# A change to a kernel

A Trainium2 kernel in Tile. Each change is traced through the code before it is run; then its result is given, and at the end why.

## The inputs

From the reference program:

~~~python
D_MODEL = 1024
BATCH = 1
SEQ = 512
DEPTH = 1
DEC_BATCH = 8
DEC_SEQ = 8
PAST_LEN = 1024
PAGE_SIZE = 128
CHUNK = 128
A_WIDTH = D_MODEL
A_GROUPS = 8
A_GDIM = A_WIDTH // A_GROUPS
N_HEADS = 16
HEAD_DIM = 64
N_KV_HEADS = 4
Q_PER_KV = N_HEADS // N_KV_HEADS
WINDOW = 128
N_BUCKETS = 32
MAX_DISTANCE = 128
D_FF = -(-8 * D_MODEL // (3 * 256)) * 256
DEEPNORM_ALPHA = (2 * DEPTH) ** 0.25
DEEPNORM_BETA = (8 * DEPTH) ** -0.25
LN_EPS = 1e-5
NEG_INF = -1e30
O_U = 0
O_V = O_U + A_WIDTH
O_Q = O_V + A_WIDTH
O_K = O_Q + N_HEADS * HEAD_DIM
O_VV = O_K + N_KV_HEADS * HEAD_DIM
O_G = O_VV + N_KV_HEADS * HEAD_DIM
IN_WIDTH = O_G + 2 * D_MODEL
kernel_name = "hybrid_gmlp_swa_sink_decoder_step"
_drawn_inputs = setup_inputs
def setup_inputs(seed: int = 0) -> dict:
    key = jax.random.key(seed)
    ks = jax.random.split(key, 24)
    f32 = jnp.float32
    nrm = lambda k, shp, sc: jax.random.normal(k, shp, f32) * sc
    return {
        "x_prompt": nrm(ks[0], (BATCH, SEQ, D_MODEL), 1.0),
        "x_sample": nrm(ks[1], (DEC_BATCH, DEC_SEQ, D_MODEL), 1.0),
        "cache_swa_k": nrm(ks[2], (DEPTH, DEC_BATCH, WINDOW, N_KV_HEADS, HEAD_DIM), 1.0),
        "cache_swa_v": nrm(ks[3], (DEPTH, DEC_BATCH, WINDOW, N_KV_HEADS, HEAD_DIM), 1.0),
        "rel_bias": nrm(ks[4], (N_BUCKETS, N_HEADS), 0.5),
        "w_in": nrm(ks[5], (DEPTH, D_MODEL, IN_WIDTH), D_MODEL ** -0.5),
        "ln_v_g": 1.0 + nrm(ks[6], (DEPTH, A_WIDTH), 0.05),
        "ln_v_b": nrm(ks[7], (DEPTH, A_WIDTH), 0.02),
        "w_s": nrm(ks[8], (DEPTH, A_GROUPS, CHUNK, CHUNK), CHUNK ** -0.5),
        "b_s": 1.0 + nrm(ks[9], (DEPTH, A_GROUPS, CHUNK), 0.1),
        "sinks": nrm(ks[10], (DEPTH, N_HEADS), 0.5),
        "w_pa": nrm(ks[11], (DEPTH, A_WIDTH, D_MODEL), A_WIDTH ** -0.5),
        "w_pb": nrm(ks[12], (DEPTH, N_HEADS * HEAD_DIM, D_MODEL), (N_HEADS * HEAD_DIM) ** -0.5),
        "w_o": nrm(ks[13], (DEPTH, D_MODEL, D_MODEL), DEEPNORM_BETA * D_MODEL ** -0.5),
        "ln1_g": 1.0 + nrm(ks[14], (DEPTH, D_MODEL), 0.05),
        "ln1_b": nrm(ks[15], (DEPTH, D_MODEL), 0.02),
        "w_gate": nrm(ks[16], (DEPTH, D_MODEL, D_FF), D_MODEL ** -0.5),
        "w_up": nrm(ks[17], (DEPTH, D_MODEL, D_FF), D_MODEL ** -0.5),
        "w_down": nrm(ks[18], (DEPTH, D_FF, D_MODEL), DEEPNORM_BETA * D_FF ** -0.5),
        "ln2_g": 1.0 + nrm(ks[19], (DEPTH, D_MODEL), 0.05),
        "ln2_b": nrm(ks[20], (DEPTH, D_MODEL), 0.02),
    }
def setup_inputs(seed=0):
    import zlib
    import numpy as np
    out = dict(_drawn_inputs(seed))
    spreads = {}
    factors = {'ln_v_b': 2.873,
     'b_s': 3.162,
     'sinks': 27.002,
     'ln1_b': 2.772,
     'ln2_b': 2.951,
     'rel_bias': 3.268}
    for name, (base, spread) in spreads.items():
        noise = np.random.default_rng([zlib.crc32(name.encode()), seed]).standard_normal(out[name].shape)
        drawn = base * np.exp(spread * noise) if base else spread * noise
        out[name] = __import__('jax').numpy.asarray(drawn.astype(out[name].dtype))
    for name, factor in factors.items():
        out[name] = (out[name] * factor).astype(out[name].dtype)
    return out
~~~

## The kernel

This version passes the check below. Parts that the changes do not touch are left out, as marked.

~~~python
import math
from contextlib import ExitStack
import numpy as np
import concourse.bacc as bacc
import concourse.bass as bass
import concourse.tile as tile
from concourse import mybir
from concourse.bass_utils import run_bass_kernel_spmd
F32 = mybir.dt.float32
F32R = mybir.dt.float32r
I32 = mybir.dt.int32
AF = mybir.ActivationFunctionType
ALU = mybir.AluOpType
AX = mybir.AxisListType
P = 128
D = 1024
KC = D // P
NP = 512
NS = 64
NT = NP + NS
HB = NT // 2
NB = NP // P
H = 16
HD = 64
G = 4
DB = 8
DS = 8
W = 128
SK = W + DS
DFF = 2816
FC = DFF // P
# ... lines 32 to 34 left out
NBKT = 32
# ... lines 36 to 38 left out
    half = NBKT // 2
# ... lines 40 to 52 left out
    col = W + np.arange(DS * SK)
# ... lines 54 to 58 left out
HALVES = ((0, 0, HB), (1, HB, NT))
EARLY = ((0, 0, 2 * P), (1, 2 * P, NT))
class Builder:
    def __init__(self, ctx, tc, I, O):
        self.tc, self.nc, self.I, self.O = tc, tc.nc, I, O
        pool = lambda name, bufs, **k: ctx.enter_context(tc.tile_pool(name=name, bufs=bufs, **k))
        self.pk = pool("pk", 1)
        self.px = pool("px", 1)
        self.pc = pool("pc", 22)
        self.pr = pool("pr", 5)
        self.ps_ = pool("psg", 4)
        self.pt = pool("pt", 2)
        self.praw = pool("praw", 3)
        self.phi = pool("phi", 4)
        self.plo = pool("plo", 4)
# ... lines 74 to 79 stand in the diff
        return self.pr.tile([P] + shape, dt, tag="r", name=name)
    def SG(self, name):
        return self.ps_.tile([P, NT], F32, tag="sg", name=name)
    def PS(self, name):
        return self.pp.tile([P, 2, 512], F32, tag="ps", name=name)
    def bank(self, name):
        return self.pb.tile([P, 512], F32, tag="b", name=name)
    def ST(self, n, name):
        return self.pst.tile([P, n], F32, tag=name, name=name)
    def split(self, hi, lo, src):
        self.nc.scalar.copy(out=hi, in_=src)
        return self.nc.vector.tensor_tensor(out=lo, in0=src, in1=hi.bitcast(F32), op=ALU.subtract)
    def fetch(self, n, parts=1):
        while len(self.raws) <= min(n, self.I["wall"].shape[0] - 1):
            i = len(self.raws)
            raw = self.praw.tile([P, 1024], F32, tag="raw", name=f"raw{i}")
            for w in range(parts):
                s = slice(w * 1024 // parts, (w + 1) * 1024 // parts)
                self.nc.sync.dma_start(out=raw[:, s], in_=self.I["wall"][i][:, s])
            self.raws.append(raw)
    def convert(self, n, parts=1, roomy=()):
        while len(self.pieces) <= min(n, self.I["wall"].shape[0] - 1):
            i = len(self.pieces)
            self.fetch(i + 2)
            if i in roomy:
                hi, lo = (self.C([1024], F32R, f"{x}{i}") for x in ("hi", "lo"))
            else:
                hi = self.phi.tile([P, 1024], F32R, tag="hi", name=f"hi{i}")
                lo = self.plo.tile([P, 1024], F32R, tag="lo", name=f"lo{i}")
            for w in range(parts):
                s = slice(w * 1024 // parts, (w + 1) * 1024 // parts)
                self.last_split = self.split(hi[:, s], lo[:, s], self.raws[i][:, s])
            self.pieces.append((hi, lo))
    def unit(self, a, parts=1, ahead=1):
        n = self.unit_no
        self.unit_no += 1
        self.convert(n + ahead, parts)
        f = lambda t: t.rearrange("p (a b) -> p a b", a=a)
        return tuple(f(t) for t in self.pieces[n])
    def weight_group(self):
# ... lines 120 to 130 stand in the diff
            k = len(ops)
            hi = self.phi.tile([P, 1024], F32R, tag="hi", name=f"ghi{n}_{k}")
            lo = self.plo.tile([P, 1024], F32R, tag="lo", name=f"glo{n}_{k}")
            self.last_split = self.split(hi[:, :w], lo[:, :w], src[:, :w])
            for i, x in enumerate(names):
                ops[x] = tuple(q(y, i).rearrange("p (c m) -> p c m", c=4) for y in (hi, lo))
        sub = lambda e, out, x, y: e.tensor_tensor(out=out, in0=x, in1=y, op=ALU.subtract)
        def sums():
# ... lines 139 to 153 stand in the diff
            xh, xl = act(c)
            on = {} if first else {"skip_group_check": True}
            self.mm(out, wh[:, c], xh, first and c == 0, False, **on)
            self.mm(out, wh[:, c], xl, False, False, **on)
            self.mm(out, wl[:, c], xh, False, last and c == 3, **on)
    def mm(self, out, l, r, start, stop, **more):
        self.last_mm = self.nc.tensor.matmul(out, l, r, start=start, stop=stop, **more)
    def fm(self, ps, u, act, blocks=HALVES, ks=range(KC)):
        wh, wl = u
        for k in ks:
            xh, xl = act(k)
            for w, xs in ((wh, (xh, xl)), (wl, (xh,))):
                for b, t0, t1 in blocks:
                    for i, x in enumerate(xs):
                        self.mm(
                            (ps[b] if isinstance(ps, list) else ps[:, b])[:, : t1 - t0], w[:, k, :], x[:, t0:t1],
                            k == 0 and w is wh and i == 0, k == KC - 1 and w is wl,
                        )
    def tm(self, out, act, wh, wl, t, first, last):
        xh, xl, xs = act
        if t < NB:
            s = slice(t * P, (t + 1) * P)
            self.mm(out, xh[:, s], wh, first, False)
            self.mm(out, xh[:, s], wl, False, False)
            self.mm(out, xl[:, s], wh, False, last)
        else:
            self.mm(out, xs, wh, first, False)
            self.mm(out, xs, wl, False, last)
# ... lines 182 to 184 left out
    def stats(self, st, z, n, half):
        if half == 0:
            st = self.pst.tile([P, 12], F32, tag="lnst", name="lnst", bufs=6)
        self.nc.vector.bn_stats(
            out=st[:n, 6 * half : 6 * half + 6], in_=z[:n, 512 * half : 512 * half + 512])
        return st
    def layer_norm(self, st, z, n, g, b):
        nc = self.nc
        mv = self.ST(2, "lnmv")
        r = self.ST(1, "lnr")
        nc.vector.bn_aggr(out=mv[:n], in_=st[:n].rearrange("p (a b) -> p a b", a=2))
        self.rstd(mv, r, n)
        nc.vector.scalar_tensor_tensor(
            out=z[:n], in0=z[:n], scalar=mv[:n, 0:1], in1=g[:n], op0=ALU.subtract, op1=ALU.mult)
        nc.vector.scalar_tensor_tensor(
            out=z[:n], in0=z[:n], scalar=r[:n], in1=b[:n], op0=ALU.mult, op1=ALU.add)
    def bcast(self, dst, src):
        self.nc.sync.dma_start(out=dst, in_=src.to_broadcast([P, src.shape[-1]]))
    def build(self):
        psum = lambda name, bufs: self.tc.tile_pool(
            name=name, bufs=bufs, space=bass.MemoryType.PSUM, reuse_waits="tile")
# ... lines 206 to 217 stand in the diff
        nc = self.nc
        self.ident = self.pk.tile([P, P], F32, name="ident")
        ones = self.SG("ones")
        nc.gpsimd.memset(ones[:, :P], 1.0)
        nc.vector.memset(ones[:, P : P + 1], 1.0)
        nc.scalar.copy(out=ones[:, P + 1 : P + 2], in_=ones[:, P : P + 1])
        nc.gpsimd.affine_select(
            out=self.ident[:], in_=ones[:, :P], pattern=[[1, P]], compare_op=ALU.is_equal,
# ... lines 226 to 231 left out
        ps = self.bank("warm")
        for _ in range(10):
            self.mm(ps, z[:, :P], z[:], True, True)
    def load_x(self):
        nc, xT = self.nc, self.I["xT"]
# ... lines 237 to 239 left out
        self.fetch(0, parts=2)
# ... lines 241 to 247 left out
    def xact(self, k):
        return self.X[:, k, :NT], self.X[:, k, NT:]
# ... lines 250 to 301 left out
        nc.scalar.copy(out=self.kraw[:, c, :], in_=ps[:, 1, HB - 192 : HB])
# ... lines 303 to 322 left out
    def values(self, between):
# ... lines 324 to 328 left out
        for t in range(NB + 1):
# ... lines 330 to 332 left out
            for k in range(KC):
                wh, wl = (w[:, k % 4, :] for w in u[k // 4])
# ... lines 335 to 344 left out
            else:
                nc.scalar.copy(out=vout[:NS, 256:512], in_=o[NS:])
                nc.vector.tensor_tensor(
                    out=self.avS[:NS], in0=o[:NS], in1=vout[:NS, 256:512], op=ALU.add)
                self.new_rows("swa_v_sample", self.avS)
    def new_rows(self, name, rows):
        o = self.O[name]
        for b in range(DB):
            self.nc.sync.dma_start(out=o[b, W - DS :], in_=rows[DS * b : DS * b + DS])
# ... lines 354 to 365 stand in the diff
        nc = self.nc
        q0 = n * P
        sc = self.PS(f"sc{g}_{n}")
        for r in range(4):
            q = self.qs[2 * g + r // 2][:, r % 2, q0 : q0 + P]
            s = slice(q0 - P if n else 0, q0 + P if n else 2 * P)
            o = sc[:, r // 2, 256 * (r % 2) : 256 * (r % 2) + 256]
            self.mm(o, q, self.kt[g][:, 0, s], True, False)
            self.mm(o, q, self.kt[g][:, 1, s], False, True)
# ... lines 375 to 387 left out
        st = self.ST(16, "att")
        nm, rs, es, rec = (st[:, 4 * i : 4 * i + 4] for i in range(4))
        nc.vector.tensor_reduce(out=nm, in_=sel, axis=AX.X, op=ALU.max, negate=True)
        sg = self.sinks[:, 4 * g : 4 * g + 4]
# ... lines 392 to 405 left out
        po = self.bank(f"pT{g}_{n}")
# ... lines 407 to 409 left out
        pt = self.R([2, 512], F32R, f"pt{g}_{n}")
# ... lines 411 to 423 left out
        po = self.bank(f"po{g}_{n}")
# ... lines 425 to 429 left out
        nc.scalar.copy(out=bot[:HD, :512], in_=po[HD:])
# ... lines 431 to 451 left out
    def sample_scores(self, kc):
        nc = self.nc
        S = self.C([DB, SK], F32, "samS")
# ... lines 455 to 466 left out
        st = self.ST(32, "satt")
# ... lines 468 to 474 left out
        nc.scalar.activation(out=es, in_=nm, func=AF.Exp, bias=self.sink_p[:, 0:1])
        nc.vector.tensor_tensor(out=rs, in0=rs, in1=es, op=ALU.add)
        nc.vector.reciprocal(out=rec, in_=rs)
        nc.vector.tensor_tensor(
            out=S[:], in0=S[:], in1=rec.unsqueeze(2).to_broadcast([P, DB, SK]), op=ALU.mult)
        return S
    def sample_turn(self, S):
        nc = self.nc
        f32c = lambda s, n: self.C(s, F32, n)
# ... lines 484 to 505 stand in the diff
            for b in range(DB):
                self.mm(o[:, b], vc[b // 4][:, b % 4, HD * g : HD * g + HD], pT[:, b, 32 * g : 32 * g + 32],
                        False, b == DB - 1)
        for g, o in enumerate(outs):
            for r in range(4):
                i = r % 2
                dst = self.yB[g][HD * i : HD * i + HD, r // 2, NP:].rearrange("p (b t) -> p b t", b=DB)
                src = o.rearrange("p b (r t) -> p b r t", r=4)[:, :, r]
# ... lines 514 to 517 left out
    def projections_and_attention(self):
        nc = self.nc
        self.X = self.px.tile([P, KC, 2 * NT], F32R, tag="x", name="X")
        self.XS = self.C([KC, P], F32R, "XS")
        misc = self.misc = self.C([1152], F32, "misc")
        self.kraw = misc[:, :384].rearrange("p (c t) -> p c t", c=2)
        self.Z = self.C([G, 4, 32], F32, "Z")
        self.kt, self.qs, self.u, self.T = [], {}, [], []
# ... lines 526 to 553 left out
        self.yB = []
# ... lines 555 to 560 left out
        for i, (g, n) in enumerate(blocks):
# ... lines 562 to 573 left out
            waiting = g, n, turned
# ... lines 575 to 582 left out
        S, vc = self.sample
        turned = self.sample_turn(S)
        self.sample_rest = lambda: self.sample_values(vc, *turned)
    def run(self, gen):
        for _ in gen:
            pass
    def column_tile(self, kind, c):
        ps = self.PS(f"ps{kind}{c}")
        u = self.unit(KC)
        self.fm(ps, u, self.xact, ks=range(7))
        yield
        self.fm(ps, u, self.xact, ks=range(7, KC))
# ... lines 595 to 604 left out
    def small_tables(self):
        nc, misc = self.nc, self.misc
        self.cmask = misc[:, 384:512].bitcast(I32)
        one = self.SG("one")
# ... lines 609 to 617 left out
        self.bcast(self.sinks, self.I["sinks"])
        nc.sync.dma_start(out=self.sink_p[:, 0:1], in_=self.I["sinks_p"])
        nc.gpsimd.tensor_scalar_mul(self.nsinks, self.sinks, -1.0)
        nc.gpsimd.tensor_scalar_mul(self.sink_p[:, 1:2], self.sink_p[:, 0:1], -1.0)
        m = one[:, 256:264]
        nc.gpsimd.affine_select(
            out=m, in_=one[:, :DB], pattern=[[-DS, DB]], compare_op=ALU.is_ge, fill=0.0, base=0,
            channel_multiplier=1)
# ... lines 626 to 637 stand in the diff
        lnb = self.C([D], F32, "lnvb")
        self.bcast(lng[:], self.I["ln_v_g"])
        self.bcast(lnb[:], self.I["ln_v_b"])
        ws = self.C([8, P], F32, "ws")
        nc.sync.dma_start(out=ws[:], in_=self.I["wsT"])
        nc.gpsimd.affine_select(
            out=ws[:], in_=ws[:], pattern=[[0, 8], [1, P]], compare_op=ALU.is_ge, fill=0.0, base=0,
# ... lines 645 to 651 stand in the diff
                out=wd[DS * b : DS * b + DS, :, DS * b : DS * b + DS], in_=self.I["wsT"][:DS, :, :DS])
        nc.gpsimd.affine_select(
            out=wd[:NS], in_=wd[:NS], pattern=[[0, 8], [1, NS]], compare_op=ALU.is_ge, fill=0.0, base=0,
# ... lines 655 to 753 stand in the diff
        nc.scalar.copy(out=t[:, :NT], in_=src[:])
        nc.vector.tensor_tensor(
            out=t[:, NT + NS :], in0=src[:, :NP], in1=t[:, :NP].bitcast(F32), op=ALU.subtract)
        nc.vector.tensor_tensor(
            out=t[:, NT : NT + NS], in0=src[:, NP:], in1=t[:, NP:NT].bitcast(F32), op=ALU.subtract)
        return t
    def tmact(self, t):
        return t[:, :NP], t[:, NT + NS :], t[:, NP : NP + 2 * NS]
    def residual(self, t, z, acc, s):
        nc = self.nc
        if t < NB:
            return nc.vector.scalar_tensor_tensor(
                out=z[:, s], in0=z[:, s], scalar=ALPHA, in1=acc, op0=ALU.mult, op1=ALU.add)
        else:
            low = self.SG("low")
            nc.scalar.copy(out=low[:NS, :512], in_=acc[NS:])
            nc.vector.scalar_tensor_tensor(
                out=z[:NS, s], in0=z[:NS, s], scalar=ALPHA, in1=low[:NS, :512], op0=ALU.mult, op1=ALU.add)
            return nc.vector.tensor_tensor(out=z[:NS, s], in0=z[:NS, s], in1=acc[:NS], op=ALU.add)
    def output_projection(self):
        nc = self.nc
        lng = self.C([D], F32, "ln1g")
        lnb = self.C([D], F32, "ln1b")
# ... lines 777 to 782 left out
        self.x1T = self.px.tile([P, KC, 2 * NT], F32R, tag="x", name="x1T")
        self.x1raw = [[self.C([4 * HB], F32, f"x1raw{a}{c}") for c in range(2)] for a in range(2)]
        acc = self.accumulators("o0")
        for n in range(4):
            wh, wl = self.unit(2, ahead=int(n < 3))
            for t in range(NB + 1):
                for i in range(2):
                    k = 2 * n + i
                    self.tm(acc[t], self.tmact(self.m[k]), wh[:, i], wl[:, i], t, k == 0, k == KC - 1)
        st = [None] * (NB + 1)
        rows = [P] * NB + [NS]
        for t in range(NB + 1):
            self.residual(t, z[t], acc[t], slice(0, 512))
            st[t] = self.stats(None, z[t], rows[t], 0)
        n = self.unit_no
        self.convert(n + 6, roomy=range(n, n + 4))
        us = [self.unit(2) for _ in range(4)]
# ... lines 800 to 807 stand in the diff
            for c in range(2):
                src = pt[c][:, : 4 * n].rearrange("p (k t) -> p k t", k=4)
                for a in range(2):
                    t0, t1 = max(t * P, a * HB), min(t * P + n, a * HB + HB)
                    if t0 < t1:
                        nc.scalar.copy(
                            out=self.x1raw[a][c].rearrange("p (k t) -> p k t", k=4)[:, :, t0 - a * HB : t1 - a * HB],
                            in_=src[:, :, t0 - t * P : t1 - t * P])
                hi = self.x1T[:, 4 * c : 4 * c + 4, t * P : t * P + n]
                lo = self.x1T[:, 4 * c : 4 * c + 4, NT + t * P : NT + t * P + n]
# ... lines 818 to 828 stand in the diff
                    self.layer_norm(st[n], z[n], rows[n], lng, lnb)
            if i in (2, 3):
                turn(order[i - 2])
        self.turn = turn
        self.x1 = z
    def ffn(self):
        nc = self.nc
# ... lines 836 to 842 stand in the diff
        turns = [(2, (spare[0], spare[3])), (NB, (spare[1][:, :256], spare[1][:, 256:])),
                 (3, (spare[0], spare[2]))]
        for i in range(4):
            self.fm(ps[i], us[i], act, blocks=EARLY[:1])
            if i < 3:
                self.turn(*turns[i])
        for i in range(4):
            self.fm(ps[i], us[i], act, blocks=EARLY[1:])
            if i % 2:
                sg = self.SG(f"silu{i // 2}")
                for b, t0, t1 in EARLY:
# ... lines 854 to 875 stand in the diff
        tt = lambda e, out, x, y, op: e.tensor_tensor(out=out, in0=x, in1=y, op=op)
        tt(nc.vector, a22, a21, a22, ALU.add)
        tt(nc.gpsimd, a21, a11, a21, ALU.subtract)
        tt(nc.vector, a11, a22, a11, ALU.subtract)
        tt(nc.vector, a12, a12, a11, ALU.subtract)
        out = []
        for i, src in ((0, a22), (1, a11), (3, a12), (2, a21)):
            hi, lo = (self.C([4, HB], F32R, f"S{i}{x}") for x in "hl")
            f = lambda t: t.rearrange("p c t -> p (c t)")
# ... lines 885 to 939 stand in the diff
        self.bcast(lng[:, 0], self.I["ln2_g"])
        self.bcast(lng[:, 1], self.I["ln2_b"])
        nu = FC // 2
        banks = lambda name, n: [self.bank(f"{name}_{i}") for i in range(n)]
# ... lines 944 to 956 stand in the diff
            self.residual(t, self.x1[t], acc[t], slice(0, 512))
            st[t] = self.stats(None, self.x1[t], rows[t], 0)
        *acc, spare = banks("d1", NB + 2)
        t3 = [acc[NB - 1][:, :256], spare[:, :256]]
        last = 4
        for n in range(nu - last):
            wh, wl = self.unit(2)
# ... lines 964 to 973 left out
        us = [self.unit(2) for _ in range(last)]
        def rest(t, out, c):
            for k in range(2 * (nu - last), FC):
                wh, wl = us[k // 2 - (nu - last)]
                self.tm(out, self.tmact(self.h[k]), wh[:, k % 2, c], wl[:, k % 2, c], t,
                        False, k == FC - 1)
# ... lines 980 to 1018 left out
def _weights(w_in, w_pa, w_pb, w_o, w_gate, w_up, w_down):
    units = []
    def fm(w):
        units.append(w.reshape(KC, P, P).transpose(1, 0, 2).reshape(P, 1024))
    def pair(w1, w2):
        b = [w.reshape(2, KC // 2, P, P).transpose(0, 2, 1, 3).reshape(2, P, 512) for w in (w1, w2)]
        units.append(np.concatenate([b[0][0], b[1][0]], 1))
        units.append(np.concatenate([b[1][1], b[0][1]], 1))
    def tm(w):
        n = w.shape[1]
        a = 1024 // n
        w = w.reshape(-1, a, P, n).transpose(0, 2, 1, 3)
        units.extend(w.reshape(-1, P, 1024))
    o_v, o_q, o_k, o_av, o_g = 1024, 2048, 3072, 3328, 3584
    col = lambda o, c: w_in[:, o + P * c : o + P * c + P]
    tm(np.concatenate([col(o_k, 0), col(o_q, 0)], 1))
    fm(col(o_q, 1))
    tm(w_in[:, o_av:o_g])
    fm(col(o_q, 2))
    start = {"q": o_q, "k": o_k, "u": 0, "g": o_g}
    for kind, c in FILLS:
# ... lines 1040 to 1052 stand in the diff
        g, u = (w[:, P * j : P * j + P] for w in (w_gate, w_up))
        if j < 2:
            fm(g)
            fm(u)
        else:
            pair(g, u)
    for i in range(2):
        tm(w_down[:, 512 * i : 512 * i + 512])
# ... lines 1061 to 1095 left out
    I = {
        n: nc.dram_tensor(f"in_{n}_dram", v.shape, mybir.dt.from_np(v.dtype), kind="ExternalInput").ap()
        for n, v in arrays.items()
    }
    O = {
        n: nc.dram_tensor(f"out_{n}_dram", s, F32, kind="ExternalOutput").ap()
        for n, (s, _) in _OUTS.items()
    }
# ... lines 1104 to 1111 left out
~~~

## The check

Each version is built for the chip and then run in the instruction-level simulator with its race detector on. The run must end, and the outputs must be finite and agree with the reference within bounds. A version can fail by a data race, a semaphore race, a deadlock, NaN or inf, wrong values, a read of memory that it has not written, or a refusal by the build. The simulator fills memory that was never written with NaN and refuses most reads of bytes that still belong to an earlier tile. Tile gives a tile its slot at its first write; tiles of one tag take their slots in the order in which the code first writes them, while other ready work may be reordered; a deadlock over slots is found when the kernel is built.

## Change 1, to the kernel above

~~~diff
--- before.py
+++ after.py
@@ -74,6 +74,7 @@
         self.pst = pool("pst", 4)
         self.pd = pool("pd", 1, space=bass.MemoryType.DRAM)
         self.unit_no, self.raws, self.pieces = 0, [], []
+        self.rest, self.todo, self.spots = None, [], ()
     def C(self, shape, dt, name):
         return self.pc.tile([P] + shape, dt, tag="c", name=name)
     def R(self, shape, dt, name):
@@ -120,11 +121,11 @@
         nc = self.nc
         n = self.unit_no
         self.unit_no += 2
-        self.fetch(n + 2)
+        self.fetch(n + 1)
         q = lambda t, i: t[:, 512 * i : 512 * i + 512]
         a, b = self.raws[n], self.raws[n + 1]
         self.pieces += [None, None]
-        t = self.pt.tile([P, 1536], F32, tag="t", name=f"t{n}")
+        t = self.pt.tile([P, 1024], F32, tag="t", name=f"t{n}")
         ops = {}
         def parts(src, *names):
             w = 512 * len(names)
@@ -139,15 +140,74 @@
             sub(nc.vector, q(t, 0), q(b, 0), q(a, 1))
             sub(nc.vector, q(a, 1), q(a, 1), q(a, 0))
             sub(nc.gpsimd, q(t, 1), q(b, 0), q(a, 1))
-            sub(nc.gpsimd, q(t, 2), q(b, 1), q(t, 1))
-        return {
-            "ops": ops,
-            "sums": sums,
-            "1": lambda: (parts(a, "B11", "T1"), self.fetch(n + 3)),
-            "2": lambda: parts(t, "T3", "T2"),
-            "3": lambda: (parts(b, "B22", "B21"), self.fetch(n + 4)),
-            "4": lambda: parts(t[:, 1024:], "T4"),
+        def step1():
+            parts(a, "B11", "T1")
+            self.fetch(n + 2)
+        def step3():
+            parts(b, "B22", "B21")
+            sub(nc.gpsimd, q(b, 1), q(b, 1), q(t, 1))
+        def step4():
+            parts(b[:, 512:], "T4")
+            self.fetch(n + 5)
+        return {"ops": ops, "sums": sums, "1": step1, "2": lambda: parts(t, "T3", "T2"), "3": step3, "4": step4}
+    def units_ahead(self):
+        one = lambda: self.convert(len(self.pieces))
+        return {"sums": lambda: None, "1": one, "2": one, "3": one}
+    def first_pair(self):
+        self.w = self.weight_group()
+        for x in ("sums", "1", "2", "3"):
+            self.w[x]()
+    def spare(self, spot):
+        if spot in self.spots and self.todo:
+            self.todo.pop(0)()
+    def pair(self, name, left, g, u, first, final, more):
+        nc = self.nc
+        x, y, z = (self.bank(f"{n}{name}")[:, :HB] for n in "xyz")
+        lo, hi = slice(0, HB), slice(HB, NT)
+        w, rest = self.w, self.rest
+        nxt = self.weight_group() if more else self.units_ahead()
+        go = lambda out, n, first=True: self.product(out, w["ops"][n], left[n], first, True)
+        add = lambda t, s, ps: nc.vector.tensor_tensor(out=t[:, s], in0=ps, in1=t[:, s], op=ALU.add)
+        nxt["sums"]()
+        go(x, "B11")
+        nc.scalar.copy(out=g[:, lo], in_=x)
+        self.spare(0)
+        go(z, "T1")
+        nc.scalar.copy(out=u[:, hi], in_=z)
+        nxt["1"]()
+        if rest:
+            rest()
+        w["4"]()
+        self.spare(2)
+        go(x, "T2", False)
+        nc.scalar.copy(out=u[:, lo], in_=x)
+        self.spare(3)
+        go(z, "B22", False)
+        add(u, lo, z)
+        go(y, "B21")
+        add(g, lo, y)
+        first()
+        nxt["3"]()
+        go(x, "T3", False)
+        add(u, hi, x)
+        nxt["2"]()
+        def finish():
+            go(x, "T4", False)
+            final(x)
+        self.rest, self.w = finish, nxt
+    def end_pairs(self):
+        self.rest()
+        self.rest = None
+    @staticmethod
+    def left(x, S):
+        out = {
+            "B11": lambda c: (x[:, c, :HB], x[:, c, NT : NT + HB]),
+            "B21": lambda c: (x[:, 4 + c, :HB], x[:, 4 + c, NT : NT + HB]),
+            "T4": lambda c: (x[:, 4 + c, HB:NT], x[:, 4 + c, NT + HB :]),
         }
+        for n, (hi, lo) in zip(("T1", "T2", "T3", "B22"), S):
+            out[n] = lambda c, hi=hi, lo=lo: (hi[:, c], lo[:, c])
+        return out
     def product(self, out, w, act, first, last):
         wh, wl = w
         for c in range(4):
@@ -206,12 +266,11 @@
         with psum("pp0", 3) as self.pp, psum("pb0", 2) as self.pb:
             self.constants()
             self.projections_and_attention()
-        with psum("pp", 4) as self.pp:
+        with psum("pb", 8) as self.pb:
             self.sample_first()
             self.gmlp()
             self.merge()
             self.output_projection()
-        with psum("pb", 8) as self.pb:
             self.ffn()
             self.ffn_down()
     def constants(self):
@@ -354,12 +413,12 @@
     def key_outputs(self):
         nc = self.nc
         kout = self.SG("kout")
-        ps = self.PS("pskout")
+        ps = self.bank("pskout")
         for c in range(2):
-            nc.tensor.transpose(ps[:, 0, P * c : P * c + P], self.kraw[:, c, :P], self.ident[:])
-            nc.tensor.transpose(ps[:NS, 0, 256 + P * c : 256 + P * c + P], self.kraw[:, c, P:], self.ident[:])
-        nc.scalar.copy(out=kout[:, :256], in_=ps[:, 0, :256])
-        nc.scalar.copy(out=kout[:NS, 256:512], in_=ps[:NS, 0, 256:512])
+            nc.tensor.transpose(ps[:, P * c : P * c + P], self.kraw[:, c, :P], self.ident[:])
+            nc.tensor.transpose(ps[:NS, 256 + P * c : 256 + P * c + P], self.kraw[:, c, P:], self.ident[:])
+        nc.scalar.copy(out=kout[:, :256], in_=ps[:, :256])
+        nc.scalar.copy(out=kout[:NS, 256:512], in_=ps[:NS, 256:512])
         nc.sync.dma_start(out=self.O["swa_k_prompt"], in_=kout[:, :256])
         self.new_rows("swa_k_sample", kout[:, 256:512])
     def attention_scores(self, g, n):
@@ -484,22 +543,23 @@
         pnew = self.SG("pnew")
         nc.vector.tensor_copy(
             out=pnew[:, :NS].rearrange("p (b j) -> p b j", b=DB), in_=S[:, :, W:])
-        ps = self.PS("pst")
-        for b in range(DB):
-            nc.tensor.transpose(ps[:, b // 4, P * (b % 4) : P * (b % 4) + P], S[:, b, :W], self.ident[:])
         pT = f32c([DB, P], "spT")
-        self.turned = nc.scalar.copy(out=pT.rearrange("p (c b) q -> p c (b q)", c=2), in_=ps[:])
-        ps2 = self.PS("pst2")
-        nc.tensor.transpose(ps2[:NS, 0, :P], pnew[:, :NS], self.ident[:])
+        for c in range(2):
+            ps = self.bank(f"pst{c}")
+            for b in range(4):
+                nc.tensor.transpose(ps[:, P * b : P * b + P], S[:, 4 * c + b, :W], self.ident[:])
+            self.turned = nc.scalar.copy(out=pT[:, 4 * c : 4 * c + 4].rearrange("p b q -> p (b q)"), in_=ps)
+        ps2 = self.bank("pst2")
+        nc.tensor.transpose(ps2[:NS, :P], pnew[:, :NS], self.ident[:])
         pN = f32c([DB, P], "spN")
         nc.vector.tensor_tensor(
-            out=pN[:NS], in0=ps2[:NS, 0, :P].unsqueeze(1).to_broadcast([NS, DB, P]),
+            out=pN[:NS], in0=ps2[:NS, :P].unsqueeze(1).to_broadcast([NS, DB, P]),
             in1=self.bmask[:NS].unsqueeze(2).to_broadcast([NS, DB, P]), op=ALU.mult)
         return pT, pN
     def sample_values(self, vc, pT, pN):
         nc = self.nc
-        po = self.PS("pso")
-        outs = [po[:HD, g // 2, 256 * (g % 2) : 256 * (g % 2) + 256].rearrange("p (b q) -> p b q", b=DB)
+        po = [self.bank(f"pso{c}") for c in range(2)]
+        outs = [po[g // 2][:HD, 256 * (g % 2) : 256 * (g % 2) + 256].rearrange("p (b q) -> p b q", b=DB)
                 for g in range(G)]
         for g, o in enumerate(outs):
             self.mm(o, self.avS[:NS, HD * g : HD * g + HD], pN[:NS, :, 32 * g : 32 * g + 32], True, False)
@@ -626,12 +686,6 @@
         nc.gpsimd.affine_select(
             out=self.bmask, in_=m, pattern=[[DS, DB]], compare_op=ALU.is_ge, fill=0.0, base=DS - 1,
             channel_multiplier=-1)
-    def gate(self, ps, j):
-        if j % 2 == 0:
-            self.T.append(self.C([2, NT], F32, f"T{j}"))
-        return self.nc.scalar.activation(
-            out=self.T[j // 2][:, j % 2].rearrange("p (b c) -> p b c", b=2), in_=ps[:, :, :HB],
-            func=AF.Sigmoid)
     def gmlp(self):
         nc = self.nc
         lng = self.C([D], F32, "lnvg")
@@ -645,7 +699,7 @@
             channel_multiplier=-1)
         bs = self.C([8, P], F32, "bs")
         self.bcast(bs.rearrange("p g t -> p (g t)"), self.I["b_s"])
-        wd = self.C([8, NS], F32, "wd")
+        wd = self.pk.tile([P, 8, NS], F32, name="wd")
         nc.gpsimd.memset(wd[:NS], 0.0)
         for b in range(DB):
             nc.sync.dma_start(
@@ -655,99 +709,146 @@
             channel_multiplier=-1)
         v = [self.R([D], F32, f"v{t}") for t in range(NB + 1)]
         st = [None] * (NB + 1)
-        for half in range(2):
+        rows = [P] * NB + [NS]
+        def tile(t, out, u, ks):
+            for k in ks:
+                wh, wl = u[k // 2]
+                self.tm(out, (*self.xact(k), self.XS[:, k, :]), wh[:, k % 2], wl[:, k % 2], t, k == 0, k == KC - 1)
+        def evacuate(t, acc, half):
             s = slice(512 * half, 512 * half + 512)
-            acc = self.accumulators(f"v{half}")
-            for n in range(4):
-                wh, wl = self.unit(2)
-                for t in range(NB + 1):
-                    for i in range(2):
-                        k = 2 * n + i
-                        self.tm(acc[t], (*self.xact(k), self.XS[:, k, :]), wh[:, i], wl[:, i], t, k == 0, k == KC - 1)
-                if n == 0 and half == 0:
-                    self.sample_rest()
-            for t in range(NB):
-                nc.scalar.activation(out=v[t][:, s], in_=acc[t], func=AF.Gelu_apprx_tanh)
-                st[t] = self.stats(st[t], v[t], P, half)
-            low = self.SG(f"vlow{half}")
-            nc.scalar.copy(out=low[:NS, :512], in_=acc[NB][NS:])
-            nc.vector.tensor_tensor(out=low[:NS, :512], in0=acc[NB][:NS], in1=low[:NS, :512], op=ALU.add)
-            nc.scalar.activation(out=v[NB][:NS, s], in_=low[:NS, :512], func=AF.Gelu_apprx_tanh)
-            st[NB] = self.stats(st[NB], v[NB], NS, half)
+            if t < NB:
+                nc.scalar.activation(out=v[t][:, s], in_=acc, func=AF.Gelu_apprx_tanh)
+            else:
+                low = self.SG(f"vlow{half}")
+                nc.scalar.copy(out=low[:NS, :512], in_=acc[NS:])
+                nc.vector.tensor_tensor(out=low[:NS, :512], in0=acc[:NS], in1=low[:NS, :512], op=ALU.add)
+                nc.scalar.activation(out=v[t][:NS, s], in_=low[:NS, :512], func=AF.Gelu_apprx_tanh)
+            st[t] = self.stats(st[t], v[t], rows[t], half)
+        norm = lambda t: self.layer_norm(st[t], v[t], rows[t], lng, lnb)
+        acc = self.accumulators("v0")
+        for n in range(4):
+            u = {n: self.unit(2)}
+            for t in range(NB + 1):
+                tile(t, acc[t], u, (2 * n, 2 * n + 1))
+            if n == 0:
+                self.sample_rest()
+            if n == 1:
+                self.input_sums()
+        for t in range(NB + 1):
+            evacuate(t, acc[t], 0)
         with self.tc.issue_after(self.turned.ins):
             for t in self.u:
                 nc.scalar.activation(out=t[:], in_=t[:], func=AF.Gelu_apprx_tanh)
-        for t in range(NB + 1):
-            n = P if t < NB else NS
-            self.layer_norm(st[t], v[t], n, lng, lnb)
-        nc.sync.dma_start(out=self.O["gmlp_v_sample"], in_=v[NB][:NS])
+        us = [self.unit(2, ahead=int(n < 3)) for n in range(4)]
+        for t in range(3):
+            acc = self.bank(f"acc_v1_{t}")
+            tile(t, acc, us, range(KC))
+            evacuate(t, acc, 1)
+            norm(t)
+        acc = [self.bank(f"acc_v1_{t}") for t in (3, NB)]
+        for k in range(KC):
+            for t in (3, NB):
+                tile(t, acc[t - 3], us, (k,))
+        for t in (3, NB):
+            evacuate(t, acc[t - 3], 1)
         self.v, self.ws, self.wd, self.bs = v, ws, wd, bs
+        self.todo = [lambda: norm(3), lambda: norm(NB)]
+    def input_sums(self):
+        nc = self.nc
+        S = [[self.C([4, HB], F32R, f"X{n}{i}") for i in "hl"] for n in ("S1", "S2", "S4")]
+        tt = lambda e, out, x, y, op: e.tensor_tensor(out=out, in0=x, in1=y, op=op)
+        for c in range(4):
+            p, q = self.SG(f"xr{c}"), self.SG(f"xr{c + 4}")
+            nc.sync.dma_start(out=p[:], in_=self.I["xT"][:, c])
+            nc.sync.dma_start(out=q[:], in_=self.I["xT"][:, c + 4])
+            a11, a21, a12, a22 = p[:, :HB], p[:, HB:], q[:, :HB], q[:, HB:]
+            tt(nc.gpsimd, a22, a21, a22, ALU.add)
+            tt(nc.vector, a11, a22, a11, ALU.subtract)
+            tt(nc.vector, a12, a12, a11, ALU.subtract)
+            for (hi, lo), a in zip(S, (a22, a11, a12)):
+                self.split(hi[:, c], lo[:, c], a)
+        self.XSums = S
+    def input_sum3(self):
+        nc = self.nc
+        hi, lo = self.X[:, :4, HB:NT], self.X[:, :4, NT + HB :]
+        for c in range(4):
+            p = self.SG(f"xs{c}")
+            nc.sync.dma_start(out=p[:], in_=self.I["xT"][:, c])
+            nc.gpsimd.tensor_tensor(out=p[:, HB:], in0=p[:, :HB], in1=p[:, HB:], op=ALU.subtract)
+            self.split(hi[:, c], lo[:, c], p[:, HB:])
+        return hi, lo
     def accumulators(self, name):
-        t = [self.PS(f"acc_{name}_{i}") for i in range(3)]
-        return [t[i // 2][:, i % 2, :] for i in range(NB + 1)]
+        return [self.bank(f"acc_{name}_{i}") for i in range(NB + 1)]
     def spatial_gate(self, g):
         nc = self.nc
         cs = slice(P * g, P * g + P)
-        ps = self.PS(f"sgu{g}")
+        ps, pn = (self.bank(f"sgu{g}_{i}") for i in range(2))
         for c in range(NB):
-            self.mm(ps[:, 0, P * c : P * c + P], self.v[c][:, cs], self.ws[:, g], True, True)
-        self.mm(ps[:, 1, :NS], self.v[NB][:NS, cs], self.wd[:NS, g], True, True)
-        y = self.SG(f"ya{g}")
-        f = lambda a: a.rearrange("p (c t) -> p c t", c=NB)
-        nc.vector.tensor_tensor(
-            out=f(y[:, :NP]), in0=f(ps[:, 0]), in1=self.bs[:, g].unsqueeze(1).to_broadcast([P, NB, P]),
-            op=ALU.add)
-        f = lambda a: a.rearrange("p (b t) -> p b t", b=DB)
-        nc.vector.tensor_tensor(
-            out=f(y[:, NP:]), in0=f(ps[:, 1, :NS]),
-            in1=self.bs[:, g, :DS].unsqueeze(1).to_broadcast([P, DB, DS]), op=ALU.add)
-        nc.vector.tensor_tensor(out=y[:], in0=y[:], in1=self.u[g // 2][:, g % 2], op=ALU.mult)
-        t = self.C([2, NT], F32R, f"yA{g}")
-        self.split(t[:, 0], t[:, 1], y[:])
-        return t
+            self.mm(ps[:, P * c : P * c + P], self.v[c][:, cs], self.ws[:, g], True, True)
+        self.mm(pn[:, :NS], self.v[NB][:NS, cs], self.wd[:NS, g], True, True)
+        u = self.u[g // 2][:, g % 2]
+        bs = self.bs[:, g]
+        for out, tok, bias, n in ((ps, slice(0, NP), bs, NB), (pn[:, :NS], slice(NP, NT), bs[:, :DS], DB)):
+            f = lambda a: a.rearrange("p (c t) -> p c t", c=n)
+            nc.vector.tensor_tensor(
+                out=f(out), in0=f(out), in1=bias.unsqueeze(1).to_broadcast([P, n, bias.shape[1]]), op=ALU.add)
+            nc.vector.tensor_tensor(out=u[:, tok], in0=out, in1=u[:, tok], op=ALU.mult)
     def merge(self):
         nc = self.nc
-        half = lambda a: a.rearrange("p (b c) -> p b c", b=2)
-        def gate(j, name, sg):
-            ps = self.PS(f"ps{name}{j}")
-            self.fm(ps, self.unit(KC), self.xact)
-            return nc.scalar.activation(out=half(sg), in_=ps[:, :, :HB], func=AF.Sigmoid)
+        for t in self.T:
+            nc.scalar.activation(out=t[:], in_=t[:], func=AF.Sigmoid)
+        left = self.left(self.X, (*self.XSums[:2], self.input_sum3(), self.XSums[2]))
+        self.first_pair()
+        T = [self.T[0][:, i] for i in range(2)]
+        gB = []
+        yA, yB = [], []
+        def part(dst, src, pool, name):
+            t = pool([2, NT], F32R, name)
+            self.split(t[:, 0], t[:, 1], src)
+            dst.append(t)
+        def gates(i, g, u, more):
+            def final(x):
+                self.copied = nc.scalar.activation(out=g[:, HB:], in_=x, func=AF.Sigmoid)
+                nc.scalar.activation(out=u[:], in_=u[:], func=AF.Sigmoid)
+            first = lambda: nc.scalar.activation(out=g[:, :HB], in_=g[:, :HB], func=AF.Sigmoid)
+            self.pair(f"g{i}", left, g, u, first, final, more)
+        self.todo += [self.key_outputs] + [lambda g=g: self.spatial_gate(g) for g in range(8)]
+        self.todo += [lambda g=g: part(yA, self.u[g // 2][:, g % 2], self.R, f"yA{g}") for g in range(4)]
+        self.spots = (2, 3)
+        with self.tc.manual_schedule():
+            for i in range(7):
+                if i in (3, 4):
+                    g, u = (self.SG(f"gb{i}_{k}") for k in range(2))
+                else:
+                    t = self.C([2, NT], F32, f"T{i}")
+                    g, u = t[:, 0], t[:, 1]
+                (T if i < 3 else gB).extend((g, u))
+                gates(i, g, u, i < 6)
+        for w in self.todo:
+            w()
+        self.todo, self.spots = [], ()
+        self.end_pairs()
+        for g in range(len(yA), 8):
+            part(yA, self.u[g // 2][:, g % 2], self.C, f"yA{g}")
         def product(j, name, y):
-            ps = self.PS(f"ps{name}{j}")
+            ps = [self.bank(f"ps{name}{j}_{b}") for b in range(2)]
             self.fm(ps, self.unit(KC), lambda k: (y[k][:, 0], y[k][:, 1]))
             return ps
-        yA = []
-        for t in self.T:
-            nc.scalar.activation(out=t[:], in_=t[:], func=AF.Sigmoid)
-        for j in range(2, 8):
-            ps = self.PS(f"psga{j}")
-            self.fm(ps, self.unit(KC), self.xact)
-            copied = self.gate(ps, j)
-            if j == 2:
-                self.key_outputs()
-            for g in range(len(yA), min(8, max(0, 3 * j - 10))):
-                yA.append(self.spatial_gate(g))
-        T = [t[:, i] for t in self.T for i in range(2)]
+        def times(ps, x, out):
+            for b, t0, t1 in HALVES:
+                nc.vector.tensor_tensor(out=out[:, t0:t1], in0=ps[b][:, :HB], in1=x[:, t0:t1], op=ALU.mult)
         for j in range(8):
-            ps = product(j, "pa", yA)
-            with self.tc.issue_after(self.last_split.ins):
-                nc.vector.tensor_tensor(out=half(T[j]), in0=ps[:, :, :HB], in1=half(T[j]), op=ALU.mult)
-        with self.tc.issue_after(copied.ins):
+            times(product(j, "pa", yA), T[j], T[j])
+        with self.tc.issue_after(self.copied.ins):
             for n, src in (("swa_k_sample", "cache_k"), ("swa_v_sample", "cache_v")):
                 nc.scalar.dma_start(out=self.O[n][:, : W - DS], in_=self.I[src][:, DS:])
-        yB = []
         for j in range(8):
-            t = self.C([2, NT], F32R, f"yBs{j}")
-            self.split(t[:, 0], t[:, 1], self.yB[j // 2][:, j % 2])
-            yB.append(t)
+            part(yB, self.yB[j // 2][:, j % 2], self.C, f"yBs{j}")
         self.m = []
         for j in range(8):
-            sg = self.SG(f"gb{j}")
-            gate(j, "gb", sg[:])
-            ps = product(j, "pb", yB)
-            nc.vector.tensor_tensor(out=half(sg[:]), in0=ps[:, :, :HB], in1=half(sg[:]), op=ALU.mult)
-            nc.gpsimd.tensor_tensor(out=sg[:], in0=sg[:], in1=T[j], op=ALU.add)
-            self.m.append(self.stacked(sg, f"m{j}"))
+            times(product(j, "pb", yB), gB[j], gB[j])
+            nc.gpsimd.tensor_tensor(out=gB[j][:], in0=gB[j][:], in1=T[j], op=ALU.add)
+            self.m.append(self.stacked(gB[j], f"m{j}"))
     def stacked(self, src, name):
         nc = self.nc
         t = self.C([2 * NT], F32R, name)
@@ -800,8 +901,7 @@
         def turn(t, pt=None):
             n = rows[t]
             if pt is None:
-                pt = self.PS(f"x1t{t}")
-                pt = pt[:, 0], pt[:, 1]
+                pt = [self.bank(f"x1t{t}_{c}") for c in range(2)]
             for k in range(KC):
                 nc.tensor.transpose(
                     pt[k // 4][:, n * (k % 4) : n * (k % 4) + n], z[t][:n, P * k : P * k + P], self.ident[:n, :n])
@@ -818,11 +918,11 @@
                 self.split(hi, lo, src)
         order = (0, 1, 2, NB, 3)
         for i, t in enumerate(order):
-            ps = self.PS(f"acc_o1_{t}")
+            ps = self.bank(f"acc_o1_{t}")
             for k in range(KC):
                 wh, wl = us[k // 2]
-                self.tm(ps[:, 0], self.tmact(self.m[k]), wh[:, k % 2], wl[:, k % 2], t, k == 0, k == KC - 1)
-            summed = self.residual(t, z[t], ps[:, 0], slice(512, 1024))
+                self.tm(ps, self.tmact(self.m[k]), wh[:, k % 2], wl[:, k % 2], t, k == 0, k == KC - 1)
+            summed = self.residual(t, z[t], ps, slice(512, 1024))
             self.stats(st[t], z[t], rows[t], 1)
             for n in order[max(0, i - 1) : i] + (order[4:] if i == 4 else ()):
                 with self.tc.issue_after(summed.ins):
@@ -836,7 +936,8 @@
         x1T = self.x1T
         act = lambda k: (x1T[:, k, :NT], x1T[:, k, NT:])
         self.h = []
-        self.hraw = [self.C([2, NT], F32, "hraw0")]
+        h0 = self.C([2, NT], F32, "hraw0")
+        self.hraw = [h0[:, i] for i in range(2)]
         us = [self.unit(KC, ahead=0) for _ in range(4)]
         ps = [[self.bank(f"ffn0_{i}_{b}") for b in range(2)] for i in range(4)]
         spare = [p[1] for p in ps]
@@ -854,22 +955,15 @@
                     s = slice(t0, t1)
                     nc.scalar.activation(out=sg[:, s], in_=ps[i - 1][b][:, : t1 - t0], func=AF.Silu)
                     nc.vector.tensor_tensor(
-                        out=self.hraw[0][:, i // 2, s], in0=ps[i][b][:, : t1 - t0], in1=sg[:, s], op=ALU.mult)
-        S = self.combinations()
-        left = {
-            "B11": lambda c: (x1T[:, c, :HB], x1T[:, c, NT : NT + HB]),
-            "B21": lambda c: (x1T[:, 4 + c, :HB], x1T[:, 4 + c, NT : NT + HB]),
-            "T4": lambda c: (x1T[:, 4 + c, HB:NT], x1T[:, 4 + c, NT + HB :]),
-        }
-        for x, (hi, lo) in zip(("T1", "T2", "T3", "B22"), S):
-            left[x] = lambda c, hi=hi, lo=lo: (hi[:, c], lo[:, c])
-        w = self.weight_group()
-        for x in ("sums", "1", "2", "3"):
-            w[x]()
-        self.rest = None
+                        out=self.hraw[i // 2][:, s], in0=ps[i][b][:, : t1 - t0], in1=sg[:, s], op=ALU.mult)
+        left = self.left(x1T, self.combinations())
+        self.first_pair()
+        self.spots = (3,)
         with self.tc.manual_schedule():
             for j in range(2, FC):
-                w = self.ffn_group(j, w, left, j + 1 == FC)
+                if j >= FC - 3:
+                    self.todo.append(lambda n=j - FC + 4: self.stack_h(n))
+                self.ffn_pair(j, left)
     def combinations(self):
         nc = self.nc
         (a11, a12), (a21, a22) = self.x1raw
@@ -885,55 +979,25 @@
             self.split(f(hi), f(lo), src)
             out.append((i, (hi, lo)))
         return [x for _, x in sorted(out, key=lambda o: o[0])]
-    def ffn_group(self, j, w, left, last):
-        nc = self.nc
-        x, y, z = (self.bank(f"{n}{j}")[:, :HB] for n in "xyz")
+    def ffn_pair(self, j, left):
+        nc = self.nc
         g, u = self.SG(f"g{j}"), self.SG(f"u{j}")
-        lo, hi = slice(0, HB), slice(HB, NT)
-        nxt = None if last else self.weight_group()
-        prepare = (lambda k: None) if last else (lambda k: nxt[k]())
-        ops = w["ops"]
-        go = lambda out, n, first=True: self.product(out, ops[n], left[n], first, True)
-        add = lambda t, s, ps: nc.vector.tensor_tensor(out=t[:, s], in0=ps, in1=t[:, s], op=ALU.add)
+        if j >= FC - 2:
+            h = u[:]
+        else:
+            if j % 2 == 0:
+                self.hpair = self.C([2, NT], F32, f"hraw{j}")
+            h = self.hpair[:, j % 2]
+        self.hraw.append(h)
         silu = lambda s, src: nc.scalar.activation(out=g[:, s], in_=src, func=AF.Silu)
-        rest = self.rest
-        prepare("sums")
-        go(x, "B11")
-        nc.scalar.copy(out=g[:, lo], in_=x)
-        go(z, "T1")
-        nc.scalar.copy(out=u[:, hi], in_=z)
-        prepare("1")
-        if rest:
-            rest()
-        w["4"]()
-        go(x, "T2", False)
-        nc.scalar.copy(out=u[:, lo], in_=x)
-        go(z, "B22", False)
-        add(u, lo, z)
-        go(y, "B21")
-        add(g, lo, y)
-        silu(lo, g[:, lo])
-        prepare("3")
-        go(x, "T3", False)
-        add(u, hi, x)
-        prepare("2")
-        if j % 2 == 0:
-            if j + 2 < FC:
-                self.hraw.append(self.C([2, NT], F32, f"hraw{j}"))
-            else:
-                t = self.pt.tile([P, 1536], F32, tag="t", name=f"hraw{j}")
-                self.hraw.append(t[:, : 2 * NT].rearrange("p (a b) -> p a b", a=2))
-        h = self.hraw[-1][:, j % 2]
-        def finish():
-            go(x, "T4", False)
-            silu(hi, x)
+        def final(x):
+            silu(slice(HB, NT), x)
             nc.vector.tensor_tensor(out=h, in0=u[:], in1=g[:], op=ALU.mult)
-        self.rest = finish
-        return nxt
+        self.pair(f"f{j}", left, g, u, lambda: silu(slice(0, HB), g[:, :HB]), final, j + 1 < FC)
     def stack_h(self, n):
         while len(self.h) < min(n, FC):
             j = len(self.h)
-            self.h.append(self.stacked(self.hraw[j // 2][:, j % 2], f"h{j}"))
+            self.h.append(self.stacked(self.hraw[j], f"h{j}"))
     def ffn_down(self):
         nc = self.nc
         lng = self.px.tile([P, 2, D], F32, tag="x", name="ln2")
@@ -944,13 +1008,13 @@
         acc = banks("d0", NB + 1)
         for n in range(nu):
             wh, wl = self.unit(2)
-            self.stack_h(2 * n + 6)
+            self.stack_h(2 * n + 4)
             for t in range(NB + 1):
                 for i in range(2):
                     k = 2 * n + i
                     self.tm(acc[t], self.tmact(self.h[k]), wh[:, i], wl[:, i], t, k == 0, k == FC - 1)
             if n == 0:
-                self.rest()
+                self.end_pairs()
         st = [None] * (NB + 1)
         rows = [P] * NB + [NS]
         for t in range(NB + 1):
@@ -1040,13 +1104,11 @@
         fm(col(start[kind], c))
     for i in range(2):
         tm(w_in[:, o_v + 512 * i : o_v + 512 * i + 512])
-    for j in range(2, 8):
-        fm(col(o_g, j))
-    for j in range(8):
-        fm(w_pa[:, P * j : P * j + P])
-    for j in range(8):
-        fm(col(o_g + D, j))
-        fm(w_pb[:, P * j : P * j + P])
+    for j in range(2, 16, 2):
+        pair(col(o_g, j), col(o_g, j + 1))
+    for w in (w_pa, w_pb):
+        for j in range(8):
+            fm(w[:, P * j : P * j + P])
     for i in range(2):
         tm(w_o[:, 512 * i : 512 * i + 512])
     for j in range(FC):
~~~

### Trace

1. Hunks in order.
- `__init__`: adds `rest`, `todo`, `spots`.
- `weight_group`: `t` shrinks to 1024 columns (tag "t"); T4 is formed in place in `q(b, 1)`; fetches become n+1, n+2, n+5 (tag "raw", 3 slots). New `pair`, `units_ahead`, `spare`, `left`.
- `build`: pool "pb" with 8 banks from `sample_first` on; "pp" is gone there.
- `key_outputs`, `sample_turn`, `sample_values`, `spatial_gate`, `turn`, `acc_o1`: `PS` becomes `bank`.
- `gate` removed; `wd` moves to pool "pk".
- `gmlp`: second half per tile, two norms deferred, `input_sums` and `input_sum3` added (tags "c", "sg"); the DMA to `gmlp_v_sample` is removed.
- `merge`: 14 gate columns go through `pair`; `yA` 0..3 use tag "r".
- `ffn`, `ffn_down`: `hraw` per column, `stack_h` early, `end_pairs`.
- `_weights`: 7 gate pairs, then `w_pa`, then `w_pb`.

2. Pair arithmetic. Rows split at HB, K splits at 512. B11, B21 are the K-halves of g's weights; B12, B22 those of u's. Unit a = [B11|B12], b = [B22|B21]. `sums`: T3 = B22−B12, T1 = B12−B11, T2 = B22−T1. `step3` splits b first, then `sub(nc.gpsimd, q(b, 1), q(b, 1), q(t, 1))` gives T4 = B21−T2, the former `q(t, 2)`. Tile orders that write after the reads of the split. `input_sums`: a22 becomes S1 = A21+A22, a11 becomes S2 = S1−A11, a12 becomes S4 = A12−S2. `input_sum3`: S3 = A11−A21. `left` zips T1, T2, T3, B22 with S1, S2, S3, S4. Then g lo = A11·B11 + A12·B21; u lo = P1+S2T2+S4B22; u hi = S1T1+P1+S2T2+S3T3, where z's copy holds S1T1 alone. These are the lines of the removed `ffn_group`, and expanding g hi = P1+S2T2+S3T3+A22·T4 gives A21B11+A22B21 up to the sign convention: P1+S2T2+S3T3 = A21(B11) + A22(T2) after cancelling, plus A22(B21−T2). It closes. u lo also needs S1T1: `add(u, lo, z)` adds z, which holds S1T1+S4B22. Correct.

3. Overwriting X. `input_sum3` writes `X[:, :4, HB:NT]` (A21). `left` reads only A11, A12 and `x[:, 4 + c, HB:NT]`. The old gate matmuls on `xact` are removed, and `gmlp`'s `tile` reads come earlier in the trace, so Tile orders the write behind them.

4. Raw slots, pair with group nxt = n. Order: fetch n+1, `sums`, step1 (reads raw n, fetch n+2), `w["4"]` (reads raw n−1, fetch (n−2)+5 = n+3), step3. Raw n+2 was already fetched by the previous pair's step4 ((n−4)+5 = n+1): that covers only n+1, so n+2 is first written after step1. Live then: n−1, n+1, and n released by step1, so n+2 has a slot. Raw n+3 needs n−1 released by step4, which waits on no fetch. In the last pair with `units_ahead`, `convert(i)` fetches i+2: raws m, m+1, m+2 beside b. m+2 waits for raw m, released by its own split. No cycle.

5. hi/lo slots (4). Entering a pair: w1, w3, w2 and the previous T4 part would need care: order of first writes is nxt1, w4, nxt3, nxt2. Entering, live are w1 (B11,T1), w3, w2, and prev4 (read in `rest`). nxt1 takes w1's slot after `go(z, "T1")`; w4 takes prev4's after `rest()`; nxt3 takes w3's after B21; nxt2 takes w2's after T3. Each release precedes in PE order.

6. Tag "sg" (4 slots) in `merge`. Pairs 3 and 4 take `gb3_0`, `gb3_1`, `gb4_0`, `gb4_1`: i = 3 is the first with gB, so these are gB[0..3], held to `stacked` in the pb loop. Other "sg" users: `kout` in `key_outputs`, todo item 3 of [norm 3, norm NB, key_outputs, 8 gates, 4 parts]; two items per pair puts it at pair 1, spot 2, before pair 3. `spatial_gate` no longer uses `SG`; `part` and `stacked` use none. `low` in `residual` comes after the pb loop. All four slots are full but nobody waits.

7. Tag "r" (5 slots). v0..v4 fill it. Items 4..11 (spatial gates) run at pair 1 spot 3 through pair 5 spot 2; yA0 at pair 5 spot 3 follows gate 7, the last reader of v in the printed lines. yA1, yA2 in pair 6, yA3 in the drain loop. Slots are free. Norms precede gate 0.

8. PSUM banks (8). `gmlp`: 5 accumulators plus 2 `pso` = 7. In a pair: previous x held to `rest`, x and z, then two spares' 2 banks each, then y: at most 8. In `ffn_down`: last x plus 5 accumulators = 6. In `spatial_gate` the in-place add has one PSUM input and a 4-byte PSUM write; the multiply has one PSUM input. Legal. The T2, T3, T4 matmuls accumulate on x without a start flag; x owns its bank, so no other start clears its bits.

9. `hraw` reads. `stack_h(n)` at j = 19, 20, 21 gives n = 1, 2, 3: h0..h2, written long before. `ffn_down` n = 0 stacks to 4; h21 is written by `end_pairs` at n = 0, read at n = 9. u20, u21 and g21 hold 3 "sg" slots. No early read.

10. Tag "c" (22 slots) in `merge`. Added: 6 XSums, T0..T2 (as before), T5, T6. XSums are released after `end_pairs`. Held: misc, u (4), yB (4), T[0], lng/lnb until the norms, ws, bs, 6 sums, 5 T tiles: 1+4+4+1+2+6+5 = 23 if misc lives. misc holds `kraw`, last read by `key_outputs` at pair 1, and ws, bs are released at pair 5 spot 2. T5 is first written at pair 5 start: u 4, yB 4, T[0], ws, bs, 6 sums, T0..T2, T5 = 21. It fits. Later: T 4, gB 2, yA 4, u: fits; pb loop: T 4, gB 2, 8 yBs, yB released, m0..: m7 makes at most 22 while T and gB are released on the way. In `gmlp` at `input_sums`: XS, misc, u 4, yB 4, T[0], lng, lnb, ws, bs, 6 sums = 21, with vc (2), pT, pN released after `sample_rest`. Tight; the allocation lines of u and yB are left out, so the counts come from their indices.

11. Space: "t" gives back 2×2 KiB, `wd` takes 8×64×4 = 2 KiB. Tag "r" grows from 4,096 to 4,608 bytes a slot for the `yA` tiles, 5 × 512 = 2,560 bytes, so the net is 512 bytes larger.

12. Removed block. The diff deletes `nc.sync.dma_start(out=self.O["gmlp_v_sample"], in_=v[NB][:NS])`. Does any new line write that output? The deferred item is `lambda: norm(NB)`, and `norm` calls only `layer_norm`. `merge`'s todo holds `key_outputs`, `spatial_gate`, `part`; the DMAs of these and of `merge` itself write `swa_k_prompt`, `swa_k_sample` and `swa_v_sample`. No added line names `gmlp_v_sample`, and v[NB]'s slot goes to yA afterwards. The deleted DMA was the writer of the normalised sample rows. The output tensor is never written, and the simulator fills unwritten memory with NaN, so it returns as NaN. No instruction reads it, so no read is refused.

13. Weighing. Certain on every schedule: `gmlp_v_sample` is unwritten, seen as NaN at the output check. Possible and earlier: a slot deadlock on tag "c" at build, where the counts reach 21 to 22 of 22 but did not exceed it. The forecast is a run that ends with NaN in that output.

Verdict before the run: it produces NaN or inf (chance of passing: 3 in 100).

### Result

The version produced NaN or inf.

~~~text
output 0 (1, 512, 1024): relative error 5.585e-07 (under 2e-2 is asked for); farthest at (0, 458, 636): 0.731280505657196 for 0.7312836647033691
output 1 (8, 8, 1024): relative error 5.516e-07 (under 2e-2 is asked for); farthest at (0, 1, 406): -2.9975554943084717 for -2.9975526332855225
output 2 (1, 1, 128, 4, 64): relative error 4.281e-07 (under 2e-2 is asked for); farthest at (0, 0, 127, 1, 17): 1.9124714136123657 for 1.912475347518921
output 3 (1, 1, 128, 4, 64): relative error 4.365e-07 (under 2e-2 is asked for); farthest at (0, 0, 99, 2, 10): -3.536783456802368 for -3.536780595779419
output 4 (1, 8, 128, 4, 64): relative error 1.094e-07 (under 2e-2 is asked for); farthest at (0, 4, 120, 1, 56): -2.734008312225342 for -2.7340049743652344
output 5 (1, 8, 128, 4, 64): relative error 1.076e-07 (under 2e-2 is asked for); farthest at (0, 1, 121, 2, 35): -0.22336889803409576 for -0.223372220993042
output 6 (1, 8, 8, 1024): relative error nan (under 2e-2 is asked for); farthest at (0, 0, 0, 0): nan for -0.6071273684501648; 65536 of 65536 elements are not finite
~~~

## Trying a fix

Step 12 found this fault. Output 6, shape (1, 8, 8, 1024), has 65536 of 65536 elements not finite: it is `gmlp_v_sample`, left without a writer. The repair must store `v[NB][:NS]` after the deferred `norm(NB)`, so the store belongs in that todo item.

~~~diff
--- before.py
+++ after.py
@@ -753,5 +753,8 @@
             evacuate(t, acc[t - 3], 1)
         self.v, self.ws, self.wd, self.bs = v, ws, wd, bs
-        self.todo = [lambda: norm(3), lambda: norm(NB)]
+        def norm_sample():
+            norm(NB)
+            nc.sync.dma_start(out=self.O["gmlp_v_sample"], in_=v[NB][:NS])
+        self.todo = [lambda: norm(3), norm_sample]
     def input_sums(self):
         nc = self.nc
~~~

The store follows `norm(NB)` in pair 0 at spot 3, so it sends all 64 normalised rows. It adds no tile. The slot of `v[NB]` now also waits for this store, but the `yA` tiles come pairs later. Under `manual_schedule` the weight loads behind it on the sync queue wait for the norm, which is earlier in the code, so no cycle forms. Outputs 0 to 5 already agree, so little should be hidden. Chance of passing: 95 in 100.

The patched version passed the check.

The run confirms that `gmlp_v_sample` lacked its writer: the try read that name from output 6's size, and the patch bears it out. The patch cures the fault and keeps both norms deferred; the loads behind the store on the sync queue now wait for the norm. `key_outputs`, the next item of `todo`, could hold the store too. The run does not show how near any slot count is to its limit, and the patched version was not run on a chip.

## Why change 1 failed

The rule comes from the check's description: the simulator fills memory that was never written with NaN, and an output is compared whether or not an instruction wrote it. Before the change, the DMA right after the norm loop in `gmlp` wrote this output; `layer_norm` itself works in SBUF only.

The printed code and the NaN in every element settle that a chip is harmed too: nothing stores the output, so it would keep whatever the buffer held, not necessarily NaN (not run).

The trace in hindsight. The forecast was right. Step 12 decided it by finding no new writer of `gmlp_v_sample`.

Two statements were false and were corrected within their own steps. Step 2, "u lo = P1+S2T2+S4B22": the sum also holds S1T1. Step 4, "Raw n+2 was already fetched": the earlier `step4` reaches n+1.

Step 10 rested on left-out lines for `misc`, u, yB and vc; its totals 21, 22 and 21 recount correctly, but the 23 has only one "2" for the two pairs that its list names (`lng`/`lnb` and `ws`/`bs`): with both pairs the list sums to 25, a set that is never live at once. Its "XSums are released after `end_pairs`" is false: `left` gives them to T1, T2 and B22 only, so their last reader is `go(z, "B22", False)` of pair 6, before `end_pairs`; they are free earlier than the step took them to be, so its totals stand. Step 6's list of other "sg" users in `merge` missed the four `xs` tiles of `input_sum3`; their last readers are the splits traced before pair 0, so the conclusion stands. Step 12's "No instruction reads it" rested on left-out lines, and v[NB]'s slot going to yA was a guess.

The build and run ended, which settles the doubt over tag "c". The patched version adds no tile, so it has the same counts.

To carry over. When a change rewrites or defers the tail of a stage, list every removed line that writes `self.O[...]` and find a line, added or kept, that writes the same part of that output after the last producer of its data.
